# A change to a kernel

A Trainium2 kernel in raw Bass. Each change is traced through the code before it is run; then its result is given, and at the end why.

## The inputs

From the reference program:

~~~python
D_MODEL = 1024
BATCH = 1
SEQ = 256
DEPTH = 2
CHUNK = 64
N_MIXERS = 2
POOL_WINDOWS = (2, 4, 8, 16)
N_POOL_GROUPS = len(POOL_WINDOWS)
POOL_GROUP_DIM = D_MODEL // N_POOL_GROUPS
HEAD_DIM = 64
N_HEADS = D_MODEL // HEAD_DIM
Q_BLOCK = 128
D_FF_DENSE = ((8 * D_MODEL // 3 + 127) // 128) * 128
N_EXPERTS = 8
TOP_K = 2
D_FF_EXPERT = 7 * D_MODEL // 2
RMS_EPS = 1e-6
N_POOL_LAYERS = (DEPTH + 1) // 2
N_ATTN_LAYERS = DEPTH // 2
N_DENSE_LAYERS = (DEPTH + 1) // 2
N_MOE_LAYERS = DEPTH // 2
NEG_INF = -1e30
kernel_name = "hybrid_pool_fox_moe_trunk"
_drawn_inputs = setup_inputs
def setup_inputs(seed: int = 0) -> dict:
    key = jax.random.key(seed)
    ks = jax.random.split(key, 16)
    D, H = D_MODEL, N_HEADS
    def nrm(k, shape, fan_in):
        return jax.random.normal(k, shape, jnp.float32) * (fan_in ** -0.5)
    x = jax.random.normal(ks[0], (BATCH, SEQ, D), jnp.float32)
    norm_g = 1.0 + 0.05 * jax.random.normal(ks[1], (DEPTH, 4, D), jnp.float32)
    pool_w = nrm(ks[2], (N_POOL_LAYERS, N_POOL_GROUPS, POOL_GROUP_DIM, POOL_GROUP_DIM), POOL_GROUP_DIM)
    pool_scale = 1.0 + 0.1 * jax.random.normal(ks[3], (N_POOL_LAYERS, D), jnp.float32)
    attn_w_in = nrm(ks[4], (N_ATTN_LAYERS, D, 3 * D + H), D)
    attn_b_f = 3.0 + 0.5 * jax.random.normal(ks[5], (N_ATTN_LAYERS, H), jnp.float32)
    attn_w_out = nrm(ks[6], (N_ATTN_LAYERS, D, D), D)
    ffn_w_gate = nrm(ks[7], (N_DENSE_LAYERS, D, D_FF_DENSE), D)
    ffn_w_up = nrm(ks[8], (N_DENSE_LAYERS, D, D_FF_DENSE), D)
    ffn_w_down = nrm(ks[9], (N_DENSE_LAYERS, D_FF_DENSE, D), D_FF_DENSE)
    moe_w_router = nrm(ks[10], (N_MOE_LAYERS, D, N_EXPERTS), D)
    moe_w_gate = nrm(ks[11], (N_MOE_LAYERS, N_EXPERTS, D, D_FF_EXPERT), D)
    moe_w_up = nrm(ks[12], (N_MOE_LAYERS, N_EXPERTS, D, D_FF_EXPERT), D)
    moe_w_down = nrm(ks[13], (N_MOE_LAYERS, N_EXPERTS, D_FF_EXPERT, D), D_FF_EXPERT)
    return {"x": x, "norm_g": norm_g, "pool_w": pool_w, "pool_scale": pool_scale,
            "attn_w_in": attn_w_in, "attn_b_f": attn_b_f, "attn_w_out": attn_w_out,
            "ffn_w_gate": ffn_w_gate, "ffn_w_up": ffn_w_up, "ffn_w_down": ffn_w_down,
            "moe_w_router": moe_w_router, "moe_w_gate": moe_w_gate,
            "moe_w_up": moe_w_up, "moe_w_down": moe_w_down}
def setup_inputs(seed=0):
    import zlib
    import numpy as np
    out = dict(_drawn_inputs(seed))
    spreads = {}
    factors = {}
    for name, (base, spread) in spreads.items():
        noise = np.random.default_rng([zlib.crc32(name.encode()), seed]).standard_normal(out[name].shape)
        drawn = base * np.exp(spread * noise) if base else spread * noise
        out[name] = __import__('jax').numpy.asarray(drawn.astype(out[name].dtype))
    for name, factor in factors.items():
        out[name] = (out[name] * factor).astype(out[name].dtype)
    return out
~~~

## The kernel

This version passes the check below. Parts that the changes do not touch are left out, as marked.

~~~python
from contextlib import ExitStack, nullcontext
import numpy as np
import concourse.bass as bass
from concourse import mybir
P = 128
D = 1024
KB = D // P
T = 256
TB = T // P
HALF = 512
POOL_WINDOWS = (2, 4, 8, 16)
POOL_G = len(POOL_WINDOWS)
# ... lines 13 to 20 left out
E = 8
# ... lines 22 to 25 left out
UNIT = 2048
# ... lines 27 to 33 left out
MOE_U0 = OUT_U0 + 4
ROUND_UNITS = 6 * N_EG
PAIRS = E // 2
X_PAIRS = 4
CAP = 128
CAP_B = 64
N_BG = 4
ELEMENTWISE = N_EG + N_BG
EXPERT_RING = [j % (RAW_SLOTS + EXTRA_SLOTS) for j in range(ROUND_UNITS)]
assert ROUND_UNITS % (RAW_SLOTS + EXTRA_SLOTS) == 0
SELECT_STEPS = 11
AHEAD = 4
LAST_YG = 10
TABLE_STEPS = 13
FIRST_STEPS = TABLE_STEPS + 9
WHOLE_UNITS = 3
C_IDENT = 0
C_ONES = 128
C_TRIS = 256
C_MASK = 384
# ... lines 54 to 60 stand in the diff
    for tb in range(TB):
        for i, to in enumerate((sel, sel2)):
            ops.tensor_scalar(to[:, tb, :], iota, gpos[:, tb, i:i + 1], None, ALU.is_equal).then_inc(chain, 1)
            n += 1
    eng.wait_ge(chain, before + n)
    for tb in range(TB):
        ops.tensor_tensor(gsel[:, tb, :], sel[:, tb, :], gate[:, tb, 0:1].to_broadcast([P, P]),
                          ALU.mult).then_inc(chain, 1)
        n += 1
    eng.wait_ge(chain, before + n)
    ops.tensor_tensor(sel[:, :, :], sel[:, :, :], sel2[:, :, :], ALU.add).then_inc(chain, 1)
# ... lines 72 to 74 left out
    for tb in range(TB):
        ops.tensor_tensor(sel2[:, tb, :], sel2[:, tb, :], gate[:, tb, 1:2].to_broadcast([P, P]),
# ... lines 77 to 79 left out
    ops.tensor_tensor(gsel[:, :, :], gsel[:, :, :], sel2[:, :, :], ALU.add).then_inc(chain, 1)
    n += 1
    ops.tensor_scalar(gpos[:, :, :], gpos_next[:, :, :], 0.0, None, ALU.add).then_inc(done, 1)
# ... lines 83 to 85 left out
def pair_follows(eng, p, pairs):
    return nullcontext() if isinstance(p, int) and p < PAIRS - 1 else eng.If(pairs[0] > p + 1)
def pair_count(eng, rtab_i):
    return eng.value_load(rtab_i[0:1, 0:1], min_val=PAIRS, max_val=PAIRS + X_PAIRS)
def trunk(nc, x_d, norm_g, pool_w, pool_scale, w_in, b_f, w_out, ffn_gate, ffn_up, ffn_down,
# ... lines 91 to 97 left out
    AX = mybir.AxisListType
    with ExitStack() as ctx:
# ... lines 100 to 103 left out
        with nc.sbuf_tensor("raw_lo", [P, RAW_SLOTS, UNIT], f32r) as raw_lo:
# ... lines 105 to 108 left out
        xn = sb("xn", [P, TB, D])
        with nc.sbuf_tensor("x_t", [P, KB, T], f32) as x_t:
            pass
        h_hi = sb("h_hi", [P, KB, T], f32r)
        with nc.sbuf_tensor("x_sq", [P, TB, D], f32) as x_sq:
            pass
        h_lo = sb("h_lo", [P, KB, T], f32r)
        with nc.sbuf_tensor("o_hi", [P, KB, T], f32r) as o_hi:
            pass
        y = sb("y", [P, TB, D])
        with nc.sbuf_tensor("gain", [P, 2, D], f32) as gain:
# ... lines 120 to 131 left out
        with nc.sbuf_tensor("aT_b2", [P, HALF], f32) as aT_b2:
# ... lines 133 to 135 left out
        with nc.sbuf_tensor("small_w", [P, KB, H + E], f32) as small_w:
            pass
        ctab = sb("ctab", [P, 12, E])
        ahead = sb("ahead", [P, E, E])
# ... lines 140 to 144 left out
        with nc.sbuf_tensor("bands", [P, POOL_G, 3 * P], f32) as bands, \
                nc.sbuf_tensor("scale", [P, D], f32) as scale:
            pass
        with ExitStack() as attn:
            def sa(name, shape, dt=f32):
                return attn.enter_context(nc.sbuf_tensor(name, shape, dt))
            with nc.sbuf_tensor("w_hi_q", [P, UNIT], f32r) as w_hi_q:
# ... lines 152 to 164 left out
            with nc.sbuf_tensor("w_hi_h", [P, UNIT], f32r) as w_hi_h:
                pass
            head_row = sa("head_row", [LO_ROW + H, H, P], f32r)
            with nc.sbuf_tensor("silu_w", [P, HALF], f32) as silu_w, nc.sbuf_tensor("act_w", [P, HALF], f32) as act_w, \
                    nc.sbuf_tensor("aT_hi_w", [P, HALF], f32r) as aT_hi_w, \
                    nc.sbuf_tensor("aT_lo_w", [P, HALF], f32r) as aT_lo_w:
                pass
            with nc.sbuf_tensor("h_whole", [P, KB, T], f32) as h_whole:
                pass
            o_lo = sa("o_lo", [P, KB, T], f32r)
            with nc.sbuf_tensor("norm_row", [1, D], f32) as norm_row:
                pass
            with nc.sbuf_tensor("w_hi_v", [P, UNIT], f32r) as w_hi_v:
# ... lines 178 to 188 left out
        topi = sb("topi", [P, TB, 8], u32)
        topf = sb("topf", [P, TB, 2])
        gate = sb("gate", [P, TB, 2])
        gtmp = sb("gtmp", [P, TB, 3])
        m12 = sb("m12", [P, TB, 2, E])
        mboth = sb("mboth", [P, TB, E])
        rank = sb("rank", [P, TB, E])
# ... lines 196 to 206 left out
        rtab_i = sb("rtab_i", [1, 1 + 2 * (PAIRS + X_PAIRS)], i32)
        sb("to_raw_extra", [P, 16])
        with nc.sbuf_tensor("raw_extra_lo", [P, EXTRA_SLOTS, UNIT], f32r) as raw_extra_lo:
            pass
        raw_extra = sb("raw_extra", [P, EXTRA_SLOTS, UNIT])
        bank = [ctx.enter_context(nc.psum_tensor(f"bank{i}", [P, HALF], f32)) for i in range(8)]
# ... lines 213 to 221 left out
        hi_ready = sem("hi_ready")
        lo_ready = sem("lo_ready")
        unit_used = sem("unit_used")
# ... lines 225 to 249 left out
        xn_done = sem("xn_done")
# ... lines 251 to 256 left out
        x_done = sem("x_done")
# ... lines 258 to 282 left out
        x_front = sem("x_front")
# ... lines 284 to 286 left out
        gexp_done = sem("gexp_done")
        m_done = sem("m_done")
        rank_psum = sem("rank_psum")
        rtab_done = sem("rtab_done")
        pairs_done = sem("pairs_done")
        gates_done = sem("gates_done")
        rank_copied = sem("rank_copied")
# ... lines 294 to 298 left out
        he_lo_done = sem("he_lo_done")
# ... lines 300 to 311 left out
        def moe_slot(j):
            place = EXPERT_RING[j % ROUND_UNITS]
# ... lines 314 to 322 left out
        def raw_slot(s):
            return raw[:, s, :] if s < RAW_SLOTS else raw_extra[:, s - RAW_SLOTS, :]
        def lo_slot(s):
            return raw_lo[:, s, :] if s < RAW_SLOTS else raw_extra_lo[:, s - RAW_SLOTS, :]
# ... lines 327 to 347 left out
        def hi_slot(u):
            s = hi_place(u)
            return w_hi[:, s, :] if s < SPLIT_SLOTS else (w_hi_h, w_hi_q, w_hi_v)[s - SPLIT_SLOTS][:, :]
# ... lines 351 to 388 left out
        def slot_of(u):
            return u % RAW_SLOTS if u < MOE_U0 else moe_slot(u - MOE_U0)
# ... lines 391 to 408 left out
        def _(sp):
            def rows(w, first, blocks, col, n):
                return w[first * P:(first + blocks) * P, col:col + n].rearrange("(b p) n -> p b n", p=P)
            def load(u, src, n):
                if u >= RAW_SLOTS:
                    sp.wait_ge(unit_used, u - RAW_SLOTS + 1)
# ... lines 415 to 423 left out
            sp.dma_start(scale[:, :], pool_scale.to_broadcast([P, D])).then_inc(scale_in, 16)
            sp.dma_start(gain[:, 1, :], norm_g[0, 1:2, :].to_broadcast([P, D])).then_inc(scale_in, 16)
            load(1, rows(ffn_gate[0], 0, KB, 0, FG), FG)
            load(2, rows(ffn_up[0], 0, KB, 0, FG), FG)
            sp.dma_start(small_w[:, :, 0:H],
                         w_in[0, :, 3 * D:3 * D + H].rearrange("(k p) n -> p k n", p=P)).then_inc(small_in, 16)
# ... lines 430 to 445 left out
            for j in range(H // 2):
                u = QK_U0 + j
                sp.wait_ge(unit_used, u - RAW_SLOTS + 1)
                for i in range(2):
                    sp.dma_start(part(raw, u % RAW_SLOTS, T)[:, :, i * P:(i + 1) * P],
                                 rows(w_in[0], 0, KB, i * D + j * P, P)).then_inc(raw_in[u % RAW_SLOTS], 16)
# ... lines 452 to 455 left out
            def raw_free(p, j):
                pair, at = divmod(j, 2 * ROUND_UNITS)
                if at < ROUND_UNITS:
                    sp.wait_ge(unit_used, p * ROUND_UNITS + (pair * ROUND_UNITS + MOE_U0 + at + 1))
                else:
                    sp.wait_ge(b_used, p * (2 * ROUND_UNITS) + (pair * 2 * ROUND_UNITS + used_b(0, at)))
            def load_e(p, j, src, n):
# ... lines 463 to 465 left out
                elif EXPERT_RING[j] < RAW_SLOTS:
                    sp.wait_ge(unit_used, MOE_U0 - RAW_SLOTS + EXPERT_RING[j] + 1)
                else:
                    sp.wait_ge(*[(unit_used, OUT_U0 + 1), (unit_used, MOE_U0), (x_done, 6),
                                 (x_done, 6)][EXPERT_RING[j] - RAW_SLOTS])
                sp.dma_start(blocks_of(raw_slot(s), n), src).then_inc(raw_in[s], 16)
# ... lines 472 to 509 left out
            for tb in range(TB):
                for half in range(2):
                    cols = slice(half * HALF, (half + 1) * HALF)
                    sp.wait_ge(x_done, 2 * 3 + 2 * tb + half + 1)
# ... lines 514 to 516 left out
        def _(sc):
            def split_hi(to, source, arrived, used):
                sc.wait_ge(raw_in[source], arrived)
                if used is not None:
                    sc.wait_ge(unit_used, used)
                nc.scalar.activation(to, raw_slot(source), ACT.Copy).then_inc(hi_ready, 1)
            def hi(u):
                split_hi(hi_slot(u), slot_of(u), landed[u], hi_free(u))
            def squares(n, tb):
                if n:
                    sc.wait_ge(x_done, n - 2 + tb + 1)
                if n == 6 and tb == 1:
                    sc.wait_ge(x_front, 1)
# ... lines 530 to 568 left out
            for half in range(2):
                cols = slice(half * HALF, (half + 1) * HALF)
                nc.scalar.activation(xn[:, 0, cols], x[:, 0, cols], ACT.Copy, scale=rstd[:, 0, 0:1]).then_inc(xn_half, 1)
# ... lines 572 to 600 left out
            def silu_dense(s, tb):
                if tb == 0:
                    sc.wait_ge(unit_used, u_gate(s) + units_f(s))
# ... lines 604 to 616 left out
            def aT_high_dense(s, tb):
# ... lines 618 to 620 left out
                elif s > 0:
                    sc.wait_ge(unit_used, u_down(s - 1) + units_f(s - 1))
# ... lines 623 to 658 left out
            for half in range(2):
                sc.wait_ge(unit_used, V_U0 + 2 * half + 2)
# ... lines 661 to 674 left out
            for j in range(H // 2):
                hi(QK_U0 + j + 2)
                sc.wait_ge(unit_used, QK_U0 + j + 1)
# ... lines 678 to 697 left out
            for half in range(2):
                sc.wait_ge(*((out_half, 1), (unit_used, MOE_U0))[half])
# ... lines 700 to 710 left out
            def he_hi(p, ahead=0):
                for i in range(2):
                    sc.wait_ge(he_psum, p * 3 + (3 * ahead + i + 1))
# ... lines 714 to 717 left out
            nc.scalar.activation(gtmp[:, :, 1:2], gtmp[:, :, 0:1], ACT.Exp).then_inc(gexp_done, 1)
# ... lines 719 to 721 left out
            def pair(p):
# ... lines 723 to 734 left out
                def silu_halves(s):
                    for h in range(halves_a(s)):
                        sc.wait_ge(unit_used, used(last_gate(s)))
                        sc.wait_ge(act_done, q0 + (2 * s - 1 + h if s else 0))
                        nc.scalar.activation(silu_a[h][:, :], bank[gate_bank[h]][:, :], ACT.Silu).then_inc(silu_done, 1)
                def aT_high_a(s, h):
                    if h == 1:
                        sc.wait_ge(unit_used, used(j_down(s, 0) + 1))
                    elif s > 0:
                        sc.wait_ge(unit_used, used(j_down(s - 1, 1) + 1))
# ... lines 745 to 761 left out
                sc.wait_ge(unit_used, used(ROUND_UNITS - 1))
# ... lines 763 to 771 left out
                if is_pair(p, PAIRS - 1):
                    sc.wait_ge(pairs_done, 1)
                    pairs[0] = pair_count(sc, rtab_i)
# ... lines 775 to 783 left out
            for p in range(PAIRS):
                pair(p)
            with sc.If(pairs[0] > PAIRS):
                with sc.Fori(PAIRS, pairs[0]) as p:
# ... lines 788 to 794 left out
                                         accum_out=sums[:, 7, tb, half:half + 1]).then_inc(sq_done, 1)
        @block.vector
        def _(ve):
            steps = [0]
            def link(ins):
                steps[0] += 1
                ins.then_inc(dve, 1)
                ve.wait_ge(dve, steps[0])
            def split_lo(high, source, ready):
                ve.wait_ge(hi_ready, ready)
                nc.vector.tensor_tensor(lo_slot(source), raw_slot(source), high.bitcast(f32),
# ... lines 806 to 818 stand in the diff
                ve.wait_ge(sq_done, sq_at(n, first + blocks - 1))
                if n % 2:
                    link(nc.vector.tensor_tensor(total, total, sums[:, n, first:first + blocks, 1], ALU.add))
                nc.vector.tensor_scalar(m4, total, 0.25 / D, 0.25 * EPS, ALU.mult, ALU.add)
                link(nc.vector.tensor_scalar(m, total, 1.0 / D, EPS, ALU.mult, ALU.add))
                link(nc.vector.tensor_scalar(r.bitcast(i32), m.bitcast(i32), -0.5, float(0x5F3759DF),
                                             ALU.mult, ALU.add))
                for scaled, op in ((m, "newton"), (m4, None)):
                    if blocks == 1:
                        link(nc.vector.scalar_tensor_tensor(t, r, scaled, r, ALU.mult, ALU.mult))
# ... lines 829 to 831 left out
                    if op:
                        link(nc.vector.scalar_tensor_tensor(r, t, -3.0, r, ALU.add, ALU.mult))
                link(nc.vector.tensor_scalar(p, t, -3.0 / 16, 5.0 / 8, ALU.mult, ALU.add))
                link(nc.vector.tensor_tensor(p, p, t, ALU.mult))
                last = nc.vector.scalar_tensor_tensor(rstd[:, n, first:first + blocks], p, -15.0 / 16, r,
                                                      ALU.add, ALU.mult)
# ... lines 838 to 843 left out
            def gain_landed(n):
                ve.wait_ge(gain_in[n % 2], 16 * (n // 2 - (1 if n % 2 == 0 else 0)))
            def norm_x(n, tb):
                gain_landed(n)
                nc.vector.scalar_tensor_tensor(xn[:, tb, :], x[:, tb, :], rstd[:, n, tb:tb + 1],
                                               gain[:, n % 2, :], ALU.mult, ALU.mult).then_inc(xn_done, 1)
            def add_normed(n, tb, scaled):
                nc.vector.scalar_tensor_tensor(x[:, tb, :], scaled[:, tb, :], rstd[:, n, tb:tb + 1], x[:, tb, :],
                                               ALU.mult, ALU.add).then_inc(x_done, 1)
            def scale_bank(n, tb, to, source, ready, beside):
                gain_landed(n)
# ... lines 855 to 868 left out
            def input_lo(phase, blocks=range(TB)):
                for b in [2 * tb + i for tb in blocks for i in range(2)]:
                    ve.wait_ge(h_hi_done, h_at(phase, b))
                    nc.vector.tensor_tensor(input_part(h_lo, phase, b), bank_blocks(phase, b),
                                            input_part(h_hi, phase, b).bitcast(f32),
                                            ALU.subtract).then_inc(h_lo_done, 1)
            nc.vector.memset(silu[:, :], 1.0).then_inc(ones_done, 1)
            def add_halves(tb):
                for half in range(2):
                    cols = slice(half * HALF, (half + 1) * HALF)
                    nc.vector.scalar_tensor_tensor(x[:, tb, cols], xn[:, tb, cols], rstd[:, 1, tb:tb + 1], x[:, tb, cols],
                                                   ALU.mult, ALU.add).then_inc((x_half, x_done)[half], 1)
            def dense_lo(tb):
                ve.wait_ge(h_hi_done, h_at(1, 2 * tb))
                tok = slice(tb * P, (tb + 1) * P)
                nc.vector.tensor_tensor(h_lo[:, :, tok], h_whole[:, :, tok], h_hi[:, :, tok].bitcast(f32),
                                        ALU.subtract).then_inc(h_lo_done, 1)
            root(0, 0)
            root(0, 1)
            for half in range(2):
                cols = slice(half * HALF, (half + 1) * HALF)
                nc.vector.tensor_scalar(xn[:, 1, cols], x[:, 1, cols], rstd[:, 0, 1:2], None, ALU.mult).then_inc(xn_half1, 1)
# ... lines 891 to 899 left out
            def pooled(tb):
                for half in range(2):
                    ve.wait_ge(*((pool_psum, tb + 1), ((y0_psum, 1), (unit_used, 1))[tb])[half])
# ... lines 903 to 905 left out
            def pooled_gain(tb):
                ve.wait_ge(y_done, 2 * tb + 2)
                nc.vector.tensor_tensor(xn[:, tb, :], y[:, tb, :], gain[:, 1, :], ALU.mult).then_inc(yg_done, 1)
# ... lines 909 to 933 left out
            nc.vector.tensor_tensor(wf2[:, :, H:2 * H], small_w[:, :, 0:H], wf2[:, :, 0:H].bitcast(f32),
                                    ALU.subtract).then_inc(small_lo, 1)
            ve.wait_ge(small_in, 64)
            nc.vector.tensor_tensor(wr_g[:, :, :], small_w[:, :, H:H + E],
                                    gain_t6[:, :, None].to_broadcast([P, KB, E]), ALU.mult).then_inc(small_lo, 1)
            def gated_dense(s, tb):
                ve.wait_ge(silu_done, at_f(s, tb))
                if tb == 0:
                    ve.wait_ge(unit_used, u_up(s) + units_f(s))
# ... lines 943 to 953 left out
            def aT_low(q):
                ve.wait_ge(aT_hi_done, q)
                nc.vector.tensor_tensor(aT_lo[:, :], bank[2][:, :], aT_hi[:, :].bitcast(f32),
                                        ALU.subtract).then_inc(aT_lo_done, 1)
            def aT_low_dense(s, tb):
                high, low = aT_dense(s, tb)
                ve.wait_ge(aT_hi_done, at_f(s, tb))
                nc.vector.tensor_tensor(low[:, :], bank[2 + tb][:, :], high[:, :].bitcast(f32),
                                        ALU.subtract).then_inc(aT_lo_done, 1)
# ... lines 963 to 1010 left out
            nc.vector.tensor_tensor_scan(ncT[:, :], fz[:, :], fz[:, :], 0.0, ALU.add, ALU.bypass).then_inc(dve, 1)
# ... lines 1012 to 1016 left out
            nc.vector.tensor_tensor(ncT2[LO_ROW:LO_ROW + H, :], ncT[:, :], ncT2[0:H, :].bitcast(f32),
                                    ALU.subtract).then_inc(ncT_done, 1)
            lo(QK_U0 + 1)
            def out_lo(j):
                ve.wait_ge(o_hi_done, j + 1)
                nc.vector.tensor_tensor(o_lo[:, j, :], bank[6][:, 0:T], o_hi[:, j, :].bitcast(f32),
                                        ALU.subtract).then_inc(o_lo_done, 1)
            for j in range(H // 2):
                ve.wait_ge(unit_used, QK_U0 + j + 1)
# ... lines 1026 to 1050 left out
            lo(OUT_U0 + 2)
            out_lo(H // 2 - 1)
            lo(OUT_U0 + 3)
# ... lines 1054 to 1056 left out
            iota8 = consts[:, C_IOTA:C_IOTA + E]
            tie, key, place, small, base, cap, big, incl, more, shift, first = (ctab[:, i, :] for i in range(11))
            nc.vector.tensor_scalar(tie, iota8, -1.0, float(E), ALU.mult, ALU.add)
            link(nc.vector.tensor_scalar(first, iota8, 0.0, float(2 * T * E), ALU.is_equal, ALU.mult))
            link(nc.vector.tensor_tensor(tie, tie, first, ALU.add))
            link(nc.vector.tensor_scalar(iota_b[:, :], iota, float(CAP_B), float(-CAP_B), ALU.is_ge, ALU.mult))
            link(nc.vector.tensor_tensor(iota_b[:, :], iota_b[:, :], iota, ALU.add))
            nc.vector.memset(rtab_i[:, :], 0)
            for i, slots in enumerate((CAP_B, CAP)):
                nc.vector.memset(slots_step[:, i, :, :], float(slots))
# ... lines 1067 to 1070 left out
            def scaled_half(half):
                cols = slice(half * HALF, (half + 1) * HALF)
                ve.wait_ge(sq_done, sq_at(5, 1) - 1 + half)
                nc.vector.tensor_tensor(v[:, 1, cols], attn_out(1, half), gain[:, 1, cols],
                                        ALU.mult).then_inc(yg_done, 1)
                yg[0] += 1
            def added_half(half):
                cols = slice(half * HALF, (half + 1) * HALF)
                scaled_ready()
                nc.vector.scalar_tensor_tensor(x[:, 1, cols], v[:, 1, cols], rstd[:, 5, 1:2], x[:, 1, cols], ALU.mult,
                                               ALU.add).then_inc((x_front, x_done)[half], 1)
            scaled_half(0)
            root(5, 1)
# ... lines 1084 to 1115 stand in the diff
            def he_lo(p, ahead=0, halves=range(2)):
                for i in halves:
                    ve.wait_ge(he_hi_done, p * 2 + (2 * ahead + i + 1))
                    nc.vector.tensor_tensor(h_lo[:, 4 * i:4 * i + 4, 0:P], bank_blocks(3, 6 + i),
                                            h_hi[:, 4 * i:4 * i + 4, 0:P].bitcast(f32),
                                            ALU.subtract).then_inc(he_lo_done, 1)
            he_lo(0, halves=[0])
# ... lines 1123 to 1148 stand in the diff
                                             iota[0:1, 0:X_PAIRS, None].to_broadcast([1, X_PAIRS, E]), ALU.is_le))
                nc.vector.max_index(order_i[:, :], order[:, :], key)
                link(nc.vector.reduce_sum(rtab[:, :], within[:, :, :], AX.X))
                nc.vector.tensor_copy(rtab_i[:, 1:1 + PAIRS], order_i[0:1, 0:PAIRS])
                nc.vector.tensor_scalar(rtab_i[:, 1 + PAIRS:1 + PAIRS + X_PAIRS], rtab[:, :], float(E - 1), None, ALU.min)
                nc.vector.tensor_copy(rtab_i[:, 1 + PAIRS + X_PAIRS:1 + 2 * PAIRS + X_PAIRS],
                                      order_i[0:1, PAIRS:2 * PAIRS]).then_inc(rtab_done, 1)
            pairs = [None]
            def pair(p):
                def lo_e(j):
                    split_lo(w_hi[:, (MOE_U0 + j) % SPLIT_SLOTS, :], moe_slot(j),
                             p * ROUND_UNITS + (MOE_U0 + j + 1 - WHOLE_UNITS))
                def used(j):
                    return p * ROUND_UNITS + (MOE_U0 + j + 1)
                def accumulate(scattered):
                    for tb in range(TB):
                        for half in range(2):
                            cols = slice(half * HALF, (half + 1) * HALF)
                            ve.wait_ge(sc_psum, scattered + (2 * tb + half + 1))
                            nc.vector.tensor_tensor(y[:, tb, cols], y[:, tb, cols], bank[4 + 2 * tb + half][:, :],
                                                    ALU.add).then_inc(acc_done, 1)
# ... lines 1170 to 1174 left out
                        split[0] += 1
                def gated_halves(s):
                    for h in range(halves_a(s)):
                        ve.wait_ge(silu_done, q0 + (2 * s + h + 1))
                        ve.wait_ge(unit_used, used(last_up(s)))
                        ve.wait_ge(aT_psum, q0 + (2 * s - 1 + h if s else 0))
                        nc.vector.tensor_tensor(act_a[h][:, :], silu_a[h][:, :], bank[up_bank[h]][:, :],
                                                ALU.mult).then_inc(act_done, 1)
                lo_to(last_up(0) + 2)
                gated_halves(0)
                for s in range(N_BG):
# ... lines 1186 to 1191 stand in the diff
                        aT_low(p * N_EG + (N_FG + 2 * s + 2))
                        lo_to(last_up(s + 1) + 2)
                        gated_halves(s + 1)
                ve.wait_ge(unit_used, used(ROUND_UNITS - 1))
                nc.vector.tensor_copy(ye[:, HALF:D], bank[5][:, :]).then_inc(ye_dve, 1)
                ve.wait_ge(acc_done, p * 8 + 2)
                accumulate(p * 8)
                for s in range(N_BG):
                    n = b_cols(s) // 2
                    ve.wait_ge(silu_done, q0 + (N_EG + s + 1))
                    ve.wait_ge(b_used, used_b(p, j_up_b(s) + units_b(s) - 1))
# ... lines 1203 to 1208 left out
                if is_pair(p, PAIRS - 1):
                    pairs[0] = pair_count(ve, rtab_i)
# ... lines 1211 to 1219 left out
            for p in range(PAIRS):
                pair(p)
            with ve.If(pairs[0] > PAIRS):
                with ve.Fori(PAIRS, pairs[0]) as p:
                    pair(p)
            assert yg[0] == LAST_YG
            gain_landed(7)
# ... lines 1227 to 1237 left out
            for tb in range(TB):
                for half in range(2):
                    cols = slice(half * HALF, (half + 1) * HALF)
                    nc.vector.scalar_tensor_tensor(x[:, tb, cols], xn[:, tb, cols], rstd[:, 7, tb:tb + 1],
                                                   x[:, tb, cols], ALU.mult, ALU.add).then_inc(x_done, 1)
        @block.tensor
        def _(pe):
# ... lines 1245 to 1249 left out
            def keep_warm(n, source=ident, to=bank[0]):
                for _ in range(n):
                    mm(to[:, 0:P], source, source, start=True, stop=True)
            def weights(u, n):
                pe.wait_ge(lo_ready, u + 1 - WHOLE_UNITS)
                return blocks_of(hi_slot(u), n), blocks_of(lo_slot(slot_of(u)), n)
            def input_transposed(phase, tb):
                if phase > 1:
                    pe.wait_ge(xn_done, 2 * (phase - 2) + tb + 1)
                source = x if phase == 1 else xn
                for i in range(2):
                    if phase == 1:
                        pe.wait_ge((x_half, x_done)[i], tb + 1)
# ... lines 1263 to 1301 left out
            for tb in range(TB):
                tok = slice(tb * P, (tb + 1) * P)
                for g in range(POOL_G):
# ... lines 1305 to 1310 left out
                    if g % 2 == 1:
                        step.then_inc((pool_psum, (y0_psum, unit_used)[tb])[g // 2], 1)
# ... lines 1313 to 1332 left out
            ffn_first(u_gate(0), bank[4], 1, range(KB)).then_inc(unit_used, 1)
            ffn_first(u_up(0), bank[5], 1, range(KB)).then_inc(unit_used, 1)
            pe.wait_ge(h_lo_done, h_at(1, 3))
            def ffn_wide(u, i, banks, free):
                hi, lo = weights(u + i, HALF)
                for tb in range(TB):
                    tok = slice(tb * P, (tb + 1) * P)
                    if i == 0 and free[tb]:
                        pe.wait_ge(*free[tb])
# ... lines 1342 to 1345 left out
                step.then_inc(unit_used, 1)
# ... lines 1347 to 1355 left out
            def ffn_down(s, i, blocks, between=None):
                hi, lo = weights(u_down(s) + i, D)
# ... lines 1358 to 1368 left out
                if TB - 1 in blocks:
                    step.then_inc(unit_used, 1)
# ... lines 1371 to 1399 left out
            def v_unit(i, blocks=range(TB)):
                hi, lo = weights(V_U0 + i, HALF)
# ... lines 1402 to 1407 left out
                if TB - 1 in blocks:
                    step.then_inc(unit_used, 1)
# ... lines 1410 to 1446 left out
            for j in range(H // 2):
                hi, lo = weights(QK_U0 + j, T)
# ... lines 1449 to 1457 left out
                step.then_inc(unit_used, 1)
# ... lines 1459 to 1478 left out
            def out_part(w, tb):
                hi, lo = weights(OUT_U0 + w, D)
                tok = slice(tb * P, (tb + 1) * P)
                for half in range(2):
                    cols = slice(half * HALF, (half + 1) * HALF)
                    for i in range(2):
                        k = 2 * w + i
                        step = three(bank[(3, 7, 1, 2)[2 * tb + half]][:, :], o_hi[:, k, tok], o_lo[:, k, tok],
                                     hi[:, i, cols], lo[:, i, cols], k == 0, k == KB - 1)
# ... lines 1488 to 1491 left out
                if tb == 1:
                    step.then_inc(unit_used, 1)
            pe.wait_ge(o_lo_done, 4)
            out_part(0, 0)
            out_part(1, 0)
            pe.wait_ge(mx_done, H)
            out_part(0, 1)
            heads_transposed(H // 2 - 1)
            head_outputs(H // 2 - 1)
            out_part(2, 0)
            out_part(1, 1)
            pe.wait_ge(o_lo_done, H // 2)
            out_part(3, 0)
            out_part(2, 1)
# ... lines 1506 to 1511 stand in the diff
                        step = nc.tensor.transpose(bank[input_bank(3, 2 * tb + i)][:, k * P:(k + 1) * P],
                                                   x[:, tb, c:c + P], ident)
                    step.then_inc(tr_done, 1)
            def router(tb):
                for k in range(KB):
                    if k % 4 == 0:
                        pe.wait_ge(x_t_done, 2 * tb + k // 4 + 1)
                    step = mm(bank[4 + tb][:, 0:E], x_t[:, k, tb * P:(tb + 1) * P], wr_g[:, k, :], start=(k == 0),
                              stop=(k == KB - 1))
                step.then_inc(lg_psum, 1)
            for tb in range(TB):
# ... lines 1523 to 1529 stand in the diff
            mm(bank[5][:, E:2 * E], before, mboth[:, 1, :], start=False, stop=True).then_inc(rank_psum, 1)
            mm(bank[4][:, 0:E], ones, mboth[:, 0, :], start=True, stop=False)
            mm(bank[4][:, 0:E], ones, mboth[:, 1, :], start=False, stop=True).then_inc(rank_psum, 1)
            def gather(ready, slots):
                pe.wait_ge(sel_ready, ready)
                for k in range(KB):
                    at = (k % (HALF // slots)) * slots
                    for tb in range(TB):
                        step = mm(bank[6 + k * slots // HALF][:, at:at + slots], xn[:, tb, k * P:(k + 1) * P],
                                  sel[:, tb, 0:slots], start=(tb == 0), stop=(tb == 1))
# ... lines 1540 to 1546 stand in the diff
                pe.wait_ge(lo_ready, p * ROUND_UNITS + (MOE_U0 + j + 1 - WHOLE_UNITS))
                return part(w_hi, s, n), blocks_of(lo_slot(moe_slot(j)), n)
            def expert_in(p, j, s, banks, units, tokens=None):
                n = b_cols(s)
                for u in units:
                    if tokens is not None and u in (0, 2):
                        pe.wait_ge(he_lo_done, tokens + u // 2)
                    hi, lo = weights_e(p, j + u, n)
                    for i in range(UNIT // n):
                        k = u * (UNIT // n) + i
                        for h in range(halves_a(s)):
                            cols = slice(h * HALF, (h + 1) * HALF)
                            step = three(bank[banks[h]][:, :], h_hi[:, k, 0:P], h_lo[:, k, 0:P], hi[:, i, cols],
                                         lo[:, i, cols], k == 0, k == KB - 1)
                    step.then_inc(unit_used, 1)
# ... lines 1562 to 1565 left out
            def pair(p):
                q0 = p * ELEMENTWISE + N_FG
                def raw_b(j, n):
                    pe.wait_ge(raw_in[moe_slot(j)], moe_landed(p, j))
                    return blocks_of(raw_slot(moe_slot(j)), n)
                def in_b(j, s, to):
                    units, n = units_b(s), b_cols(s) // 2
                    for u in range(units):
                        w = raw_b(j + u, 2 * n)
                        for i in range(KB // units):
                            k = u * (KB // units) + i
                            for t in range(2):
                                step = mm(to[t * CAP_B:(t + 1) * CAP_B, 0:n], h_b[:, k, :], w[:, i, t * n:(t + 1) * n],
# ... lines 1579 to 1605 left out
                def down_a(s, h):
                    pe.wait_ge(aT_lo_done, q0 + (2 * s + h + 1))
                    for i in range(2):
                        hi, lo = weights_e(p, j_down(s, h) + i, D)
# ... lines 1610 to 1616 left out
                        step.then_inc(unit_used, 1)
                pe.wait_ge(he_lo_done, p * 2 + 2)
# ... lines 1619 to 1662 left out
                if is_pair(p, PAIRS - 1):
                    pe.wait_ge(pairs_done, 1)
# ... lines 1665 to 1681 left out
                with pair_follows(pe, p, pairs):
                    gather(p * 2 + 4, CAP)
                pe.wait_ge(aT_lo_done, q0 + ELEMENTWISE)
                down_b(N_BG - 1)
                with pair_follows(pe, p, pairs):
# ... lines 1687 to 1690 left out
                    for tb in range(TB):
                        for half in range(2):
                            rows_t = slice(half * CAP_B, (half + 1) * CAP_B)
                            mm(bank[4 + 2 * tb + half][:, :], gselT[rows_t, tb * P:(tb + 1) * P], ye[rows_t, 0:HALF],
                               start=True, stop=True).then_inc(sc_psum, 1)
            for p in range(PAIRS):
                pair(p)
            with pe.If(pairs[0] > PAIRS):
                with pe.Fori(PAIRS, pairs[0]) as p:
                    pair(p)
            pe.wait_ge(ye_act, pairs[0] * 2)
            pe.wait_ge(gT_done, pairs[0] * 2)
            for tb in range(TB):
                for half in range(2):
                    rows_t = slice(half * CAP_B, (half + 1) * CAP_B)
                    mm(last_out(tb, half), gselT[rows_t, tb * P:(tb + 1) * P], ye[rows_t, 0:HALF], start=False,
# ... lines 1707 to 1728 stand in the diff
            base, cap, big, incl, more, shift, most = (ctab[:, i, :] for i in (4, 5, 6, 7, 8, 9, 10))
            po.wait_ge(pairs_done, 1)
            nc.gpsimd.tensor_tensor(more, incl, big, ALU.subtract).then_inc(pool_step, 1)
            po.wait_ge(pool_step, 1)
            nc.gpsimd.tensor_scalar(shift, more, float(CAP + CAP_B), float(PAIRS * (CAP + CAP_B)), ALU.mult,
                                    ALU.add).then_inc(pool_step, 1)
# ... lines 1735 to 1741 stand in the diff
            nc.gpsimd.tensor_scalar(over[:, :, :], over[:, :, :], 0.0, None, ALU.is_ge).then_inc(pool_step, 1)
            nc.gpsimd.tensor_tensor(rank[:, :, :], rank[:, :, :], base[:, None, :].to_broadcast([P, TB, E]),
                                    ALU.add).then_inc(pool_step, 1)
            po.wait_ge(pool_step, 7)
            nc.gpsimd.tensor_tensor(over[:, :, :], over[:, :, :], shift[:, None, :].to_broadcast([P, TB, E]),
                                    ALU.mult).then_inc(pool_step, 1)
            po.wait_ge(pool_step, 8)
            nc.gpsimd.tensor_tensor(rank[:, :, :], rank[:, :, :], over[:, :, :], ALU.add).then_inc(pool_step, 1)
            po.wait_ge(pool_step, 9)
            nc.gpsimd.tensor_tensor(prod[:, :, :, :], m12[:, :, :, :],
                                    rank[:, :, None, :].to_broadcast([P, TB, 2, E]), ALU.mult).then_inc(pool_step, 1)
            po.wait_ge(pool_step, 10)
            nc.gpsimd.tensor_tensor(prod[:, :, :, 0:4], prod[:, :, :, 0:4], prod[:, :, :, 4:8],
                                    ALU.add).then_inc(pool_step, 1)
            po.wait_ge(pool_step, 11)
            nc.gpsimd.tensor_tensor(prod[:, :, :, 0:2], prod[:, :, :, 0:2], prod[:, :, :, 2:4],
                                    ALU.add).then_inc(pool_step, 1)
            po.wait_ge(pool_step, 12)
            nc.gpsimd.tensor_tensor(gpos[:, :, :], prod[:, :, :, 0], prod[:, :, :, 1], ALU.add).then_inc(pool_step, 1)
            po.wait_ge(pool_step, TABLE_STEPS)
            for tb in range(TB):
                for i, to in enumerate((gsel, sel2)):
                    nc.gpsimd.tensor_scalar(to[:, tb, :], iota_a, gpos[:, tb, i:i + 1], None,
                                            ALU.is_equal).then_inc(pool_step, 1)
            po.wait_ge(pool_step, TABLE_STEPS + 4)
            po.wait_ge(gates_done, 1)
            for tb in range(TB):
                for i, to in enumerate((gsel, sel2)):
                    nc.gpsimd.tensor_tensor(to[:, tb, :], to[:, tb, :], gate[:, tb, i:i + 1].to_broadcast([P, P]),
                                            ALU.mult).then_inc(pool_step, 1)
            po.wait_ge(pool_step, TABLE_STEPS + 8)
            nc.gpsimd.tensor_tensor(gsel[:, :, :], gsel[:, :, :], sel2[:, :, :], ALU.add).then_inc(pool_step, 1)
            nc.gpsimd.tensor_scalar(gpos[:, :, :], gpos[:, :, :], float(-P), None, ALU.add).then_inc(sel_done, 1)
            po.wait_ge(pool_step, FIRST_STEPS)
            po.wait_ge(rtab_done, 1)
            pairs = po.value_load(rtab_i[0:1, 0:1], min_val=PAIRS, max_val=PAIRS + X_PAIRS)
            factor = rstd[:, 6, :, None].to_broadcast([P, TB, P])
            with po.Fori(0, pairs) as p:
                po.wait_ge(gT_psum, p * 2 + 1)
                po.wait_ge(sel_done, p * 2 + 1)
                select(po, nc.gpsimd, pool_step, p * (2 * SELECT_STEPS) + FIRST_STEPS, gpos, gpos_next, slots_step[:, 0, :, :], gate,
                       factor, sel, sel2, gsel, iota_b[:, :], sel_ready, sel_done, ALU)
                po.wait_ge(gT_psum, p * 2 + 2)
                po.wait_ge(sel_done, p * 2 + 2)
# ... lines 1786 to 1822 left out
~~~

## The check

Each version is built for the chip and then run in the instruction-level simulator with its race detector on. The run must end, and the outputs must be finite and agree with the reference within bounds. A version can fail by a data race, a semaphore race, a deadlock, NaN or inf, wrong values, a read of memory that it has not written, or a refusal by the build. The simulator fills memory that was never written with NaN and refuses most reads of bytes that still belong to an earlier tile.

## Change 1, to the kernel above

~~~diff
--- before.py
+++ after.py
@@ -54,7 +54,7 @@
 C_IOTA = 768
 C_ALL = 896
 WARM_START = 8
-WARM = (8, 6, 0, 8, 0, 4, 6)
+WARM = (8, 6, 4, 7, 3, 5, 6)
 def select(eng, ops, chain, before, gpos, gpos_next, step, gate, factor, sel, sel2, gsel, iota, ready, done, ALU):
     ops.tensor_tensor(gpos_next[:, :, :], gpos[:, :, :], step, ALU.subtract).then_inc(chain, 1)
     n = 1
@@ -806,13 +806,6 @@
                                         ALU.subtract).then_inc(lo_ready, 1)
             def lo(u):
                 split_lo(hi_slot(u), slot_of(u), u + 1 - WHOLE_UNITS)
-            def lo_half(u, half):
-                cols = slice(half * (UNIT // 2), (half + 1) * (UNIT // 2))
-                ve.wait_ge(hi_ready, u + 1 - WHOLE_UNITS)
-                step = nc.vector.tensor_tensor(lo_slot(slot_of(u))[:, cols], raw_slot(slot_of(u))[:, cols],
-                                               hi_slot(u)[:, cols].bitcast(f32), ALU.subtract)
-                if half == 1:
-                    step.then_inc(lo_ready, 1)
             def root(n, first, blocks=1):
                 m, m4, r, t, p = (root_t[:, i, first:first + blocks] for i in range(5))
                 total = sums[:, n, first:first + blocks, 0]
@@ -1084,32 +1077,36 @@
             added_half(0)
             scaled_half(1)
             added_half(1)
-            def top_two(tb):
+            def top_found(tb):
                 ve.wait_ge(lg_psum, tb + 1)
                 link(nc.vector.tensor_copy(lg[:, tb, :], bank[4 + tb][:, 0:E]))
                 link(nc.vector.max(top[:, tb, :], lg[:, tb, :]))
                 link(nc.vector.max_index(topi[:, tb, :], top[:, tb, :], lg[:, tb, :]))
-                link(nc.vector.tensor_copy(topf[:, tb, :], topi[:, tb, 0:2]))
-                for i in range(2):
-                    step = nc.vector.tensor_scalar(m12[:, tb, i, :], iota8, topf[:, tb, i:i + 1], None, ALU.is_equal)
-                link(step)
-                nc.vector.tensor_tensor(mboth[:, tb, :], m12[:, tb, 0, :], m12[:, tb, 1, :],
-                                        ALU.add).then_inc(m_done, 1)
-            top_two(0)
-            lo_half(MOE_U0, 0)
-            top_two(1)
+            top_found(0)
+            gain_landed(6)
+            nc.vector.tensor_tensor(xn[:, 1, :], x[:, 1, :], gain[:, 0, :], ALU.mult).then_inc(xn_done, 1)
+            nc.vector.tensor_tensor(xn[:, 0, HALF:D], x[:, 0, HALF:D], gain[:, 0, HALF:D], ALU.mult).then_inc(xn_done, 1)
+            top_found(1)
+            link(nc.vector.tensor_copy(topf[:, :, :], topi[:, :, 0:2]))
+            link(nc.vector.tensor_tensor(m12[:, :, :, :], iota8[:, None, None, :].to_broadcast([P, TB, 2, E]),
+                                         topf[:, :, :, None].to_broadcast([P, TB, 2, E]), ALU.is_equal))
+            nc.vector.tensor_tensor(mboth[:, :, :], m12[:, :, 0, :], m12[:, :, 1, :], ALU.add).then_inc(m_done, 1)
             root(6, 0, TB)
+            ve.wait_ge(m_done, 1)
             ve.wait_ge(m_done, 2)
             link(nc.vector.tensor_scalar(away[:, :, :], mboth[:, :, 0:1], float(-2 * T), float(2 * T),
                                          ALU.mult, ALU.add))
             ve.wait_ge(rank_psum, 1)
             rank_ps = bank[5][:, 0:TB * E].rearrange("p (b e) -> p b e", e=E)
-            count = bank[4][:, 0:E]
+            count = ctab[:, 11, :]
             link(nc.vector.tensor_tensor(pos0[:, :, :], rank_ps[:, :, 0:1], away[:, :, :], ALU.add))
             for tb in range(TB):
                 nc.vector.tensor_scalar(sel[:, tb, :], iota, pos0[:, tb, :], rstd[:, 6, tb:tb + 1],
                                         ALU.is_equal, ALU.mult).then_inc(sel_ready, 1)
-            lo_half(MOE_U0, 1)
+            lo(MOE_U0)
+            nc.vector.tensor_copy(rank[:, :, :], rank_ps).then_inc(rank_copied, 1)
+            ve.wait_ge(rank_psum, 2)
+            nc.vector.tensor_copy(count, bank[4][:, 0:E]).then_inc(rank_copied, 1)
             link(nc.vector.tensor_tensor(gtmp[:, :, 0:1], top[:, :, 1:2], top[:, :, 0:1], ALU.subtract))
             nc.vector.tensor_tensor(gtmp[:, :, 0:1], gtmp[:, :, 0:1], rstd[:, 6, :, None],
                                     ALU.mult).then_inc(gap_done, 1)
@@ -1123,26 +1120,26 @@
             lo(MOE_U0 + 1)
             he_lo(0, halves=[1])
             lo(MOE_U0 + 2)
-            ve.wait_ge(rank_psum, 2)
-            link(nc.vector.scalar_tensor_tensor(key, count, float(E), tie, ALU.mult, ALU.add))
-            link(nc.vector.tensor_tensor(ahead[:, :, :], key[:, None, :].to_broadcast([P, E, E]),
-                                         key[:, :, None].to_broadcast([P, E, E]), ALU.is_gt))
-            link(nc.vector.reduce_sum(place, ahead[:, :, :], AX.X))
-            nc.vector.tensor_scalar(base, place, float(CAP + CAP_B), None, ALU.mult)
-            link(nc.vector.tensor_scalar(small, place, float(PAIRS), None, ALU.is_ge))
-            link(nc.vector.tensor_scalar(cap, small, float(CAP_B - CAP), float(CAP), ALU.mult, ALU.add))
-            link(nc.vector.scalar_tensor_tensor(base, small, float(CAP - PAIRS * (CAP + CAP_B)), base,
-                                                ALU.mult, ALU.add))
-            link(nc.vector.tensor_tensor(big, count, cap, ALU.is_gt))
-            link(nc.vector.tensor_tensor_scan(incl, big, big, 0.0, ALU.add, ALU.bypass))
-            nc.vector.tensor_scalar(rtab_i[:, 0:1], incl[0:1, E - 1:E], float(PAIRS), None,
-                                    ALU.add).then_inc(pairs_done, 1)
             lo(MOE_U0 + 3)
-            nc.vector.tensor_copy(rank[:, :, :], rank_ps).then_inc(rank_copied, 1)
-            ve.wait_ge(gexp_done, 1)
-            link(nc.vector.tensor_scalar(gtmp[:, :, 2:3], gtmp[:, :, 1:2], 1.0, None, ALU.add))
-            link(nc.vector.reciprocal(gate[:, :, 0:1], gtmp[:, :, 2:3]))
-            nc.vector.tensor_tensor(gate[:, :, 1:2], gate[:, :, 0:1], gtmp[:, :, 1:2], ALU.mult).then_inc(gates_done, 1)
+            def shares():
+                ve.wait_ge(rank_copied, 2)
+                link(nc.vector.scalar_tensor_tensor(key, count, float(E), tie, ALU.mult, ALU.add))
+                link(nc.vector.tensor_tensor(ahead[:, :, :], key[:, None, :].to_broadcast([P, E, E]),
+                                             key[:, :, None].to_broadcast([P, E, E]), ALU.is_gt))
+                link(nc.vector.reduce_sum(place, ahead[:, :, :], AX.X))
+                nc.vector.tensor_scalar(base, place, float(CAP + CAP_B), None, ALU.mult)
+                link(nc.vector.tensor_scalar(small, place, float(PAIRS), None, ALU.is_ge))
+                link(nc.vector.tensor_scalar(cap, small, float(CAP_B - CAP), float(CAP), ALU.mult, ALU.add))
+                link(nc.vector.scalar_tensor_tensor(base, small, float(CAP - PAIRS * (CAP + CAP_B)), base,
+                                                    ALU.mult, ALU.add))
+                link(nc.vector.tensor_tensor(big, count, cap, ALU.is_gt))
+                link(nc.vector.tensor_tensor_scan(incl, big, big, 0.0, ALU.add, ALU.bypass))
+                nc.vector.tensor_scalar(rtab_i[:, 0:1], incl[0:1, E - 1:E], float(PAIRS), None,
+                                        ALU.add).then_inc(pairs_done, 1)
+                ve.wait_ge(gexp_done, 1)
+                link(nc.vector.tensor_scalar(gtmp[:, :, 2:3], gtmp[:, :, 1:2], 1.0, None, ALU.add))
+                link(nc.vector.reciprocal(gate[:, :, 0:1], gtmp[:, :, 2:3]))
+                nc.vector.tensor_tensor(gate[:, :, 1:2], gate[:, :, 0:1], gtmp[:, :, 1:2], ALU.mult).then_inc(gates_done, 1)
             def order_table():
                 nc.vector.max(order[:, :], key)
                 link(nc.vector.tensor_tensor(within[:, :, :], incl[0:1, None, :].to_broadcast([1, X_PAIRS, E]),
@@ -1186,6 +1183,7 @@
                     lo_to(min(before_transpose(s) + 2, ROUND_UNITS - 1))
                     aT_low(p * N_EG + (N_FG + 2 * s + 1))
                     if is_pair(p, 0) and s == 0:
+                        shares()
                         order_table()
                     if s < N_BG - 1:
                         lo_to(j_down(s, 0) + 3)
@@ -1506,6 +1504,8 @@
             out_part(3, 1)
             def residual_transposed(tb):
                 for i in range(2):
+                    if tb == 1:
+                        keep_warm(WARM[2 + 2 * i])
                     pe.wait_ge(*((x_done, 5), (x_done, 5), (x_front, 1), (x_done, 6))[2 * tb + i])
                     for k in range(4):
                         c = (4 * i + k) * P
@@ -1523,7 +1523,7 @@
                 residual_transposed(tb)
                 router(tb)
             keep_warm(WARM[5])
-            pe.wait_ge(m_done, 2)
+            pe.wait_ge(m_done, 1)
             ones, before = consts[:, C_ONES:C_ONES + P], consts[:, C_TRIS:C_TRIS + P]
             mm(bank[5][:, 0:E], before, mboth[:, 0, :], start=True, stop=True)
             mm(bank[5][:, E:2 * E], ones, mboth[:, 0, :], start=True, stop=False)
@@ -1540,7 +1540,7 @@
                     if at + slots == HALF:
                         step.then_inc(he_psum, 1)
             keep_warm(WARM[3])
-            pe.wait_ge(xn_done, 4)
+            pe.wait_ge(xn_done, 5)
             gather(2, CAP)
             def weights_e(p, j, n):
                 s = (MOE_U0 + j) % SPLIT_SLOTS
@@ -1707,22 +1707,19 @@
                        stop=True).then_inc(last_psum, 1)
         @block.gpsimd
         def _(po):
-            free = {3: (x_done, 2), 4: (x_done, 2), 5: (x_done, 4), 6: (xn_done, 2), 7: (x_done, 6)}
+            free = {3: (x_done, 2), 4: (x_done, 2), 5: (x_done, 4), 6: (xn_done, 2), 7: (he_lo_done, 2)}
             for n in range(3, 8):
                 po.wait_ge(*free[n])
                 po.dma_start(gain[:, n % 2, :],
                              norm_g[n // 4, n % 4:n % 4 + 1, :].to_broadcast([P, D])).then_inc(gain_in[n % 2], 16)
                 if n == 6:
                     po.wait_ge(gain_in[0], 32)
-                    for tb in range(TB):
-                        po.wait_ge(x_done, 5 + tb)
-                        if tb == 1:
-                            po.wait_ge(x_front, 1)
-                        nc.gpsimd.tensor_tensor(xn[:, tb, :], x[:, tb, :], gain[:, 0, :], ALU.mult).then_inc(xn_done, 1)
+                    po.wait_ge(x_done, 5)
+                    nc.gpsimd.tensor_tensor(xn[:, 0, 0:HALF], x[:, 0, 0:HALF], gain[:, 0, 0:HALF],
+                                            ALU.mult).then_inc(xn_done, 1)
                 if n == 4:
                     po.wait_ge(unit_used, V_U0 + 3)
                     po.dma_start(head_row[:, :, :], heads_d.bitcast(f32r)).then_inc(heads_in, 16)
-            po.wait_ge(unit_used, MOE_U0)
             for tb in range(TB):
                 nc.gpsimd.memset(y[:, tb, :], 0.0).then_inc(acc_done, 1)
             iota_a = consts[:, C_IOTA:C_IOTA + P]
@@ -1735,7 +1732,7 @@
             nc.gpsimd.tensor_tensor(most, cap, base, ALU.add).then_inc(pool_step, 1)
             po.wait_ge(pool_step, 3)
             nc.gpsimd.tensor_tensor(shift, shift, most, ALU.subtract).then_inc(pool_step, 1)
-            po.wait_ge(rank_copied, 1)
+            po.wait_ge(rank_copied, 2)
             nc.gpsimd.tensor_tensor(over[:, :, :], rank[:, :, :], cap[:, None, :].to_broadcast([P, TB, E]),
                                     ALU.subtract).then_inc(pool_step, 1)
             po.wait_ge(pool_step, 5)
~~~

### Trace

1. Hunks in order.
- `WARM` gets new counts at indices 2 to 5; only a number of warm-up matmuls on `bank[0]`.
- `lo_half` is removed.
- `top_two` becomes `top_found`. Two vector multiplies fill parts of `xn`. One merged `topf`/`m12`/`mboth` chain increments `m_done`. A wait `m_done` 1 is added. `count` moves from `bank[4]` to `ctab[:, 11, :]`. `lo(MOE_U0)` replaces the two halves, and copies of rank and count increment `rank_copied`.
- The arithmetic for `key`, `place`, `base`, `cap`, `big`, `incl` and the pair count, and the gate arithmetic, move into `shares()`.
- `shares()` is called in `pair(0)` at `s == 0`, ahead of `order_table()`.
- `residual_transposed(1)` gets `keep_warm` calls.
- PE waits `m_done` 1 instead of 2.
- PE waits `xn_done` 5 instead of 4.
- GpSimd: `free[7]` becomes `(he_lo_done, 2)`, only `xn[:, 0, 0:HALF]` is computed there, and the wait `unit_used, MOE_U0` goes.
- GpSimd waits `rank_copied` 2.

2. `lo_half`: its two calls did one `lo_ready` increment, at `half == 1`. The new `lo(MOE_U0)` goes through `split_lo`, which also increments `lo_ready` by 1, and it stands ahead of `lo(MOE_U0 + 1)`. The count of `lo_ready` is unchanged, and the order of units is kept.

3. `xn_done`: do the increments still reach the value waited for? The normed phase gives 2, as `free[6]` waits `(xn_done, 2)`. New increments are one by GpSimd for `xn[:, 0, 0:HALF]`, one by Vector for `xn[:, 1, :]`, and one by Vector for `xn[:, 0, HALF:D]`. That makes 5, the value before `gather(2, CAP)`. A wait for all five is independent of the order between the two engines. The regions cover both blocks completely: block 0 columns 0 to 511 and 512 to 1023, block 1 all.

4. Can these increments disturb the earlier wait for 2 on GpSimd? Vector runs `gain_landed(6)` first, which waits `gain_in[0]` for 16 * (3 - 1) = 32. That second load is issued only after GpSimd has passed `(xn_done, 2)`. The wait for 2 therefore cannot be met by the new ones.

5. Reads of `x` by the new multiplies: `x[:, 1, :]` comes from `added_half(0)` and `added_half(1)` on Vector itself, with `top_found(0)` and its three links in between. The Trainium skill warns that the automatic DRAIN after a Vector instruction does not make a same-engine read-after-write safe, and names a semaphore as removing the staleness; here each of the three links waits on the semaphore of a later Vector instruction, which covers the writes of `added_half`. GpSimd reads `x[:, 0, 0:HALF]` after `x_done` 5, which block 0 has reached.

6. Merged top-two: `topf` is `[P, TB, 2]`, read from `topi[:, :, 0:2]`. The comparison broadcasts `iota8` and `topf` to `[P, TB, 2, E]`, the shape of `m12`. `mboth[:, :, :]` is `[P, TB, E]`, and its inputs `m12[:, :, 0, :]` and `m12[:, :, 1, :]` have that shape. Each producer is linked. Shapes and data are sound.

7. `m_done`: how many increments are there now? Before, `top_two(tb)` ended in `.then_inc(m_done, 1)` and was called for `tb` 0 and 1, giving 2. After, `top_found` has no `m_done` increment at all, and the merged line
`nc.vector.tensor_tensor(mboth[:, :, :], m12[:, :, 0, :], m12[:, :, 1, :], ALU.add).then_inc(m_done, 1)`
runs once, outside a loop. The semaphore reaches 1.

8. Who waits? On PE the changed line is `pe.wait_ge(m_done, 1)`, which is met. On Vector, after `root(6, 0, TB)`, the text reads
`ve.wait_ge(m_done, 1)`
`ve.wait_ge(m_done, 2)`
The first is added; the second is an unchanged context line that stays in the new version. With the value at 1 the first passes and the second does not.

9. Could another line supply a second increment? The printed parts contain no other `then_inc(m_done, ...)`. The passing version needed exactly the two from `top_two` for its waits of 2, and PE's wait for both blocks' masks could have been too early if a third increment existed elsewhere. Vector's own later instructions cannot help, since its wait precedes them in its queue. So Vector stands at 2 for ever.

10. What follows: `away`, `pos0` and `sel` are never computed, so `sel_ready` does not rise. PE stops at `pe.wait_ge(sel_ready, ready)` in `gather`, if not before. GpSimd, after issuing the load for n = 6 and its multiply, stops at `free[7]`, `(he_lo_done, 2)`, because `he_lo` lies after the stuck wait. No engine can release Vector.

11. Remaining places, briefly. `count` in `ctab[:, 11, :]`: `ctab` has 12 rows, and the existing names use 0 to 10, so row 11 is in range; it is written from `bank[4]` after `rank_psum` 2 and read in `shares()` after `rank_copied` 2. Both copies are on Vector, so the total of 2 is right, and GpSimd's wait of 2 covers both. `pairs_done` is raised once in `shares()`, which precedes `order_table()`, so `incl` and `key` exist when read. `rtab_i` column 0 is still written in `pair(0)`, before the `PAIRS - 1` load.

12. `keep_warm` on `bank[0]` within `residual_transposed(1)`: what else uses that bank then depends on `input_bank`, which is left out. In `router(0)` PE waits `x_t_done` 2, so block 0's transposes were consumed by then. The calls add no increments. This cannot be taken further from the printed lines.

13. GpSimd's removed wait `unit_used, MOE_U0` before the `y` memsets is covered by order if `he_lo_done` 2 is reached, because that comes after the gather, which follows the output projection on PE.

14. Weighing: the accesses traced above close, and the one certain fault is the wait for `m_done` 2 against a single increment, met on every schedule. The forecast is a run that stops with Vector waiting on `m_done`, PE behind it on `sel_ready`, and GpSimd on `he_lo_done`.

Verdict before the run: it deadlocks (chance of passing: 3 in 100).

### Result

The version deadlocked.

~~~text
DeadlockException: Deadlock detected!
simulate(): machine quiescent with 46 timeline(s) still parked — deadlock:
  core 0 I-11260: parked on SemWait { wait: SyncWait { sync_type: semaphore, id: 193, ant_name: Some("he_lo_done"), wait_mode: sem_ge_imm, wait_value: Some(2), wait_reg: None }, receive_overhead_ns: 8 }
  core 0 I-1315: parked on SemWait { wait: SyncWait { sync_type: semaphore, id: 191, ant_name: Some("he_psum"), wait_mode: sem_ge_imm, wait_value: Some(1), wait_reg: None }, receive_overhead_ns: 8 }
  core 0 I-191: parked on SemWait { wait: SyncWait { sync_type: semaphore, id: 116, ant_name: Some("unit_used"), wait_mode: sem_ge_imm, wait_value: Some(51), wait_reg: None }, receive_overhead_ns: 0 }
  core 0 I-3250: parked on SemWait { wait: SyncWait { sync_type: semaphore, id: 182, ant_name: Some("m_done"), wait_mode: sem_ge_imm, wait_value: Some(2), wait_reg: None }, receive_overhead_ns: 7 }
  core 0 I-6403: parked on SemWait { wait: SyncWait { sync_type: semaphore, id: 200, ant_name: Some("sel_ready"), wait_mode: sem_ge_imm, wait_value: Some(2), wait_reg: None }, receive_overhead_ns: 29 }
[cut]
~~~

## Trying a fix

Steps 7 to 10 found it: I-3250 parks on `m_done` 2, while the merged `mboth` line increments once. `sel_ready` 2, `he_psum` 1 and `he_lo_done` 2 wait downstream. The repair must drop that stale wait; the added wait for 1 covers both blocks' masks.

~~~diff
--- before.py
+++ after.py
@@ -1094,5 +1094,4 @@
             root(6, 0, TB)
             ve.wait_ge(m_done, 1)
-            ve.wait_ge(m_done, 2)
             link(nc.vector.tensor_scalar(away[:, :, :], mboth[:, :, 0:1], float(-2 * T), float(2 * T),
                                          ALU.mult, ALU.add))
~~~

The single increment now releases Vector, and `away` still reads a complete `mboth`, so `sel_ready` can reach 2 and the gather can start once `xn_done` is 5. No count changes. The remaining risk lies in what the stop hid: `keep_warm` on `bank[0]` between block 1's transposes, with `input_bank` left out, and the later `pairs_done` and `gates_done` in `shares()`, which other engines' left-out lines may need sooner. The printed waits close, so a pass is more likely than not. Chance of passing: 77 in 100.

The patched version passed the check.

The run ended and its outputs passed, which confirms that nothing but the stale wait held Vector in the simulator; the patched version was not run on a chip. The patch cures the fault: it takes out one wait, adds no order and gives up no part of the change. The forecast's risks about `bank[0]` and `shares()` rested on left-out lines and did not show in the run. The other hunks ran only together, so none is proven alone.

## Why change 1 failed

The rule is that a wait for a count above the semaphore's present value plus all increments that can still come is never met; it follows from the code's counts. Before the change the two calls of `top_two` gave exactly the two increments that the wait of 2 needed. The Trainium skill's page on debugging hangs lists unsatisfiable semaphore waits among the usual causes, so a chip would hang too (not run).

The trace in hindsight. The forecast was right. Steps 7 and 8 decided it, and they hold. Step 10 followed the stop to `sel_ready` and `he_lo_done`; it left out `he_psum` 1 and `unit_used` 51, the latter likely a load waiting for PE to use a unit. Step 9 inferred from the passing counts that no left-out line raises `m_done`; the parked wait shows that none supplied the second increment. Step 12 rested on the left-out `input_bank`, and step 13 on order around the output projection. The patched version keeps both of those places, and its simulator pass shows no fault there, which settles nothing about a chip.

To carry over. When per-block instructions that each raise a semaphore are merged into one, recount the total of increments and compare it with each remaining wait on that semaphore, including unchanged context lines beside a newly added wait.
